# A change to a kernel

A Trainium2 kernel in raw Bass. Each change is traced through the code before it is run; then its result is given, and at the end why.

## The inputs

From the reference program:

~~~python
D_MODEL = 1024
BATCH = 1
SEQ = 128
DEPTH = 1
DEC_BATCH = 1
DEC_SEQ = 1024
PAST_LEN = 128
GRID_W = 64
EPS = 1e-6
NEG_INF = -1e30
NA_HEADS = 6
NA_DIM = 64
NA_WIDTH = NA_HEADS * NA_DIM
NA_ROWS = 8
NA_COLS = 16
NA_QBLOCK = 16
NA_KBLOCK = 32
RPB_ROWS = 2 * NA_ROWS - 1
RPB_COLS = 2 * NA_COLS - 1
CTX_QBLOCK = 128
ML_HEADS = 4
ML_DIM = 96
ML_WIDTH = ML_HEADS * ML_DIM
ML_CHUNK = 64
ML_FORGET_BIAS = 3.0
POOL_WINDOWS = (2, 4, 8, 16)
POOL_GROUPS = 4
POOL_DIM = 64
POOL_WIDTH = POOL_GROUPS * POOL_DIM
MIX_WIDTH = NA_WIDTH + ML_WIDTH + POOL_WIDTH
N_GATE_COLS = 4 * ML_HEADS
IN_COLS = 3 * NA_WIDTH + 4 * ML_WIDTH + N_GATE_COLS + POOL_WIDTH
N_EXPERTS = 16
N_EXPERT_GROUPS = 4
EXPERTS_PER_GROUP = N_EXPERTS // N_EXPERT_GROUPS
TOP_K = 2
D_EXPERT = 512
ADA_DIM = 6 * D_MODEL
kernel_name = 'hybrid_na_mlstm_pool_moe_diffusion_step'
~~~

The reference program's inputs, by name, type and shape:

~~~text
x_prompt: float32 [1, 128, 1024]
x_sample: float32 [1, 1024, 1024]
cache_k_attn: float32 [1, 1, 128, 6, 64]
cache_v_attn: float32 [1, 1, 128, 6, 64]
state_mlstm_C: float32 [1, 1, 2, 4, 96, 96]
state_mlstm_n: float32 [1, 1, 2, 4, 96]
state_mlstm_m: float32 [1, 1, 2, 4]
c: float32 [1, 1024]
c_ctx: float32 [1024]
w_ada: float32 [1, 1024, 6144]
b_ada: float32 [1, 6144]
norm1: float32 [1, 1024]
w_in: float32 [1, 1024, 2960]
b_in: float32 [1, 2960]
rpb: float32 [1, 6, 15, 31]
ml_norm: float32 [1, 384]
w_pool: float32 [1, 4, 64, 64]
pool_scale: float32 [1, 256]
w_out: float32 [1, 1024, 1024]
norm2: float32 [1, 1024]
w_router: float32 [1024, 16]
b_router: float32 [16]
w_gate: float32 [1, 16, 1024, 512]
w_up: float32 [1, 16, 1024, 512]
w_down: float32 [1, 16, 512, 1024]
final_norm: float32 [1024]
~~~

## The kernel

This version passes the check below. Parts that the changes do not touch are left out, as marked.

~~~python
from contextlib import ExitStack
import numpy as np
import concourse.bass as bass
from concourse import mybir
F32 = mybir.dt.float32
U32 = mybir.dt.uint32
I32 = mybir.dt.int32
ALU = mybir.AluOpType
ACT = mybir.ActivationFunctionType
AX = mybir.AxisListType
P = 128
D = 1024
KD = D // P
LAT, CTX = 1024, 128
TOK = LAT + CTX
NT = TOK // P
# ... lines 17 to 19 left out
BANK = 512
SB_COLUMNS = 52992
HEADS, HD = 6, 64
# ... lines 23 to 30 left out
MH, MD = 4, 96
# ... lines 32 to 36 left out
N_GATES = 16
C_QA, C_KA, C_VA = 0, AW, 2 * AW
C_QB = 3 * AW
C_KB, C_VB, C_OB, C_TAIL = C_QB + MW, C_QB + 2 * MW, C_QB + 3 * MW, C_QB + 4 * MW
TAIL = N_GATES + PW
NE, EG, EPG, DF = 16, 4, 4, 512
# ... lines 43 to 47 left out
MAX_CHUNKS = (2 * TOK - NE) // CHUNK + NE
MIN_CHUNKS = 2 * TOK // CHUNK
CHUNKS = MAX_CHUNKS + 2
# ... lines 51 to 54 left out
        self.engine, self.sem, self.n = engine, sem, 0
# ... lines 56 to 61 left out
    def link(self, instruction):
        self.add(instruction)
        self.settle()
# ... lines 65 to 67 left out
    def take(self, shape, rows=P):
        n = int(np.prod(shape))
        a = self.tensor[0:rows, self.at:self.at + n]
        self.at += n
        self.high = max(self.high, self.at)
        assert self.at <= self.columns, (self.at, self.columns)
        if len(shape) == 2:
            a = a.rearrange("p (a b) -> p a b", a=shape[0])
        if len(shape) == 3:
            a = a.rearrange("p (a b c) -> p a b c", a=shape[0], b=shape[1])
        return a
def bc(ap, shape):
    return ap.to_broadcast(list(shape))
def program(nc, x_all, cache_k, cache_v, state_C, state_n, state_m, c_both, w_ada, b_ada, norm1, w_in, b_in,
            rpb_pad, ml_norm, w_pool, pool_scale, w_out, norm2, w_router, b_router, w_gate, w_up, w_down,
            final_norm, k_ident, k_upper, k_sel, k_scanmask, k_reset, k_winmask, k_band, k_chunk_ids, k_token_ids,
            y_all, out_k, out_v, out_C, out_n, out_m):
    ctx = ExitStack()
    with ctx, nc.allow_non_contiguous_dma(reason="biases, states and modulation inputs as columns"):
        sb = ctx.enter_context(nc.sbuf_tensor("sb", [P, SB_COLUMNS], F32))
        ps = ctx.enter_context(nc.psum_tensor("ps", [P, 8 * BANK], F32))
        ar = Arena(sb, SB_COLUMNS)
        def sem(name):
            return ctx.enter_context(nc.semaphore(name))
        def bank(n, cols=BANK, at=0):
            return ps[:, n * BANK + at:n * BANK + at + cols]
# ... lines 94 to 96 left out
        slot_token = nc.dram_tensor("slot_token", [SLOTS, 1], I32, kind="Internal").ap()
        slot_y = nc.dram_tensor("slot_y", [SLOTS, D], F32, kind="Internal").ap()
        ident = ar.take([P])
        gate = [ar.take([NT]) for _ in range(2)]
        slot = [ar.take([NT]) for _ in range(2)]
# ... lines 102 to 108 stand in the diff
        slots_zeroed = sem("slots_zeroed")
        out_stored = sem("out_stored")
        stored = [0]
        ar.columns -= NT * MW
        og = sb[:, ar.columns:ar.columns + NT * MW].rearrange("p (t n) -> p t n", t=NT)
        start_h = ar.at
# ... lines 115 to 121 stand in the diff
        ada = [ar.take([KD, BANK]) for _ in range(2)]
        brow = ar.take([6 * D])
        nrow = ar.take([2, D])
# ... lines 125 to 135 left out
        squares, mean_ready, guess_ready = sem("n1_squares"), sem("n1_mean"), sem("n1_guess")
        MOD_BLOCKS, EARLY_BLOCKS, AHEAD = 6 * D // BANK, 2 * D // BANK, 2
        ada_src = w_ada.rearrange("(k p) n -> p k n", p=P)
        def load_ada(sp, n):
            if n >= 2:
                sp.wait_ge(mod_mm, n - 1)
            sp.dma_start(ada[n % 2], ada_src[:, :, n * BANK:(n + 1) * BANK]).then_inc(ada_loaded[n % 2], 16)
# ... lines 143 to 150 left out
        def read_ada(dve, n):
            dve.wait_ge(mod_mm, n + 1)
            cols_n = slice(n * BANK, (n + 1) * BANK)
            nc.vector.tensor_tensor(mrow[0:2, cols_n], bank(2 + n % 2)[0:2], brow[0:2, cols_n], ALU.add).then_inc(mod_evac, 1)
        def scale_ada(part, v):
            row = mrow[0:2, part * D:(part + 1) * D]
# ... lines 157 to 162 stand in the diff
        with nc.Block() as block:
            @block.sync
            def _(sp):
                for v in range(2):
                    sp.dma_start(cc[:, v, :], c_both[v].rearrange("(k p) -> p k", p=P)).then_inc(c_ready, 16)
                sp.dma_start(brow[0:2], bass.AP(b_ada.tensor, 0, [[0, 2], [1, 6 * D]])).then_inc(c_ready, 16)
                for v, n in enumerate((norm1, norm2)):
                    sp.dma_start(nrow[0:2, v], bass.AP(n.tensor, 0, [[0, 2], [1, D]])).then_inc(c_ready, 16)
                for n in range(EARLY_BLOCKS + AHEAD):
                    load_ada(sp, n)
                sp.wait_ge(mod_ready, 1)
                sp.dma_start(mod_rows[:, 0:2 * D], mrow[0:2, 0:2 * D]).then_inc(mod_stored, 16)
                sp.wait_ge(mod_stored, 16)
            @block.scalar
            def _(act):
                st = Steps(act, act_mod)
                act.dma_start(ident, k_ident).then_inc(const_ready, 16)
                act.wait_ge(c_ready, 16 * 5)
                nc.scalar.activation(ce, cc, ACT.Exp, scale=-1.0).then_inc(silu_exp, 1)
# ... lines 182 to 186 left out
                for t in range(NT):
                    if t:
                        st.settle()
                    st.add(nc.scalar.activation(sq_junk, x_res[:, t, :], ACT.Square, accum_out=ss[:, t:t + 1]))
# ... lines 191 to 198 stand in the diff
                st = Steps(dve, dve_mod)
                dve.wait_ge(silu_exp, 1)
                st.link(nc.vector.tensor_scalar(ce, ce, 1.0, None, ALU.add))
                st.link(nc.vector.reciprocal(ce, ce))
# ... lines 203 to 208 left out
                nc.vector.tensor_scalar(ss, ss, 1.0 / D, EPS, ALU.mult, ALU.add).then_inc(mean_ready, 1)
                dve.wait_ge(guess_ready, 1)
                newton(st, y0, nt1, ss)
            @block.tensor
            def _(pe):
                pe.wait_ge(silu_done, 1)
                for n in range(EARLY_BLOCKS):
                    multiply_ada(pe, n)
        def mod_row(part):
            return bass.AP(mod_rows.tensor, part * D, [[0, P], [6 * D, 2], [1, D]])
        def side(t):
            return 1 if t == CTX_TILE else 0
# ... lines 221 to 223 left out
        def norm_stage(tag, x, rinv, rows_of, nat, outT, sp_more=None, pe_more=None, dve_more=None, dve_last=None, pool_more=None, pe_first=None, dve_first=None, rows=None):
# ... lines 225 to 234 left out
            with nc.Block() as block:
                @block.sync
                def _(sp):
                    if not rows:
                        load_rows_of((scale_row, shift_row), rows_of, sp, row_loaded)
                    if sp_more:
                        sp_more(sp)
                @block.scalar
                def _(act):
                    for t in range(NT):
                        act.wait_ge(turned, t + 1)
                        for half in range(2):
                            ins = nc.scalar.activation(
                                outT[:, 4 * half:4 * half + 4, t * P:(t + 1) * P],
                                bank(4 * (t % 2) + half).rearrange("p (k t) -> p k t", k=4), ACT.Copy)
                        ins.then_inc(copied, 1)
                @block.gpsimd
                def _(pool):
                    if pool_more:
                        pool_more(pool, nat_ready)
# ... lines 255 to 290 left out
        def rest_sp(sp):
            for n in range(FROM, MOD_BLOCKS):
                load_ada(sp, n)
            sp.dma_start(rpb_rows, bass.AP(rpb_pad.tensor, 0, [[PADW, HEADS * RPB_R], [0, GRID_W], [1, PADW]])).then_inc(mod_stored, 16)
# ... lines 295 to 317 left out
        ar.at = mark_h
# ... lines 319 to 348 left out
        with nc.Block() as block:
            @block.sync
            def _(sp):
                src = w_in.rearrange("(k p) n -> p k n", p=P)
                sp.dma_start(mln, bass.AP(ml_norm.tensor, 0, [[0, P], [1, MW]])).then_inc(bias_loaded, 16)
                sp.dma_start(bias_a, b_in[0:2 * AW].rearrange("(b p) -> p b", p=P)).then_inc(bias_loaded, 16)
                sp.dma_start(bias_b[0:MD], b_in[C_QB:C_QB + 2 * MW].rearrange("(b p) -> p b", p=MD)).then_inc(bias_loaded, 16)
                for c0, at in ofs.items():
                    n = TAIL if c0 == C_TAIL else MW
                    sp.dma_start(bias_row[:, at:at + n], bass.AP(b_in.tensor, c0, [[0, P], [1, n]])).then_inc(bias_loaded, 16)
# ... lines 359 to 386 left out
            def _(pool):
                nc.gpsimd.memset(zero_tile, 0.0).then_inc(zero_ready, 1)
                nc.gpsimd.memset(qaT, 0.0).then_inc(sig_in, 1)
                nc.gpsimd.memset(vb, 1.0).then_inc(sig_in, 1)
                nc.gpsimd.memset(gi, 0.0).then_inc(sig_in, 1)
                nc.gpsimd.memset(gf, 0.0).then_inc(sig_in, 1)
                pool.wait_ge(zero_ready, 1)
                pool.dma_start(slot_token.rearrange("(p c) o -> p (c o)", p=P), zero_tile[:, 0:N_SLOT_TILES].bitcast(I32)).then_inc(slots_zeroed, 16)
                with pool.Fori(MIN_TILES, N_SLOT_TILES) as j:
                    pool.dma_start(slot_y[bass.ds(j * P, P), :], zero_tile).then_inc(slots_zeroed, 16)
                pool.wait_ge(slots_zeroed, 16 * (1 + N_SLOT_TILES - MIN_TILES))
            @block.scalar
            def _(act):
                act.wait_ge(proj_evac, last_of[1] + 1)
                nc.scalar.activation(og, og, ACT.Exp, scale=-1.0).then_inc(sig_exp, 1)
            @block.vector
            def _(dve):
# ... lines 404 to 406 left out
                for i, (g, b, m, t0, tn) in enumerate(units):
# ... lines 408 to 410 left out
                    if groups[g][0] == "T":
                        if c0 < C_VA:
                            dst, bias = (qaT if c0 == C_QA else kaT), bias_a[:, (c0 // P) + b:(c0 // P) + b + 1]
                            scale = HD ** -0.5 if c0 == C_QA else 1.0
                        else:
                            col = (0 if c0 == C_QB else MH) + b
                            dst, bias = (qbT if c0 == C_QB else kbT), bias_b[0:MD, col:col + 1]
                            scale = float(MD) ** -0.5 if c0 == C_QB else 1.0
                        if c0 == C_QA:
                            for half in range(2):
                                rows = slice(HD * half, HD * half + HD)
                                ins = nc.vector.tensor_scalar(qaT[rows, 2 * b + half, t0:t0 + tn], p[rows, 0:tn], bias[rows],
                                                              scale, ALU.add, ALU.mult)
                        else:
                            ins = nc.vector.tensor_scalar(dst[0:m, b, t0:t0 + tn], p[0:m, 0:tn], bias, scale, ALU.add, ALU.mult)
                    else:
                        row = bias_row[:, ofs[c0]:ofs[c0] + m]
                        if c0 == C_VA:
                            ins = nc.vector.tensor_tensor(va[:, b, :], p[:, 0:m], row, ALU.add)
                        elif c0 == C_VB:
                            ins = nc.vector.tensor_tensor(vb[:, b, :, 0:MD], p[:, 0:m].rearrange("p (h d) -> p h d", h=MH),
                                                          row.rearrange("p (h d) -> p h d", h=MH), ALU.add)
                        elif c0 == C_OB:
                            ins = nc.vector.tensor_tensor(og[:, b, :], p[:, 0:m], row, ALU.add)
                        else:
# ... lines 436 to 440 left out
                            ins = nc.vector.tensor_tensor(pin[:, b, :], p[:, N_GATES:TAIL], row[:, N_GATES:TAIL], ALU.add)
                    ins.then_inc(proj_evac, 1)
# ... lines 443 to 449 left out
        ar.at = start_h
        mix = ar.take([NT, D])
        ar.at = after_proj
# ... lines 453 to 464 left out
        def load_table(sp, h):
            for half in range(2):
                for s0, n, dr in ((0, EDGE_SLOTS, 1 - half), (EDGE_SLOTS, INNER_ROWS, 3 - half)):
                    src = bass.AP(rpb_rows.tensor, (h * RPB_R + dr) * GRID_W * PADW + GRID_W - 1,
                                  [[PADW - 1, GRID_W], [GRID_W * PADW, n], [1, GRID_W]])
                    sp.dma_start(tab[h % 2][GRID_W * half:GRID_W * (half + 1), s0:s0 + n, :], src).then_inc(tab_in[h % 2], 16)
# ... lines 471 to 480 left out
        with nc.Block() as block:
            @block.sync
            def _(sp):
                sp.dma_start(band, k_band).then_inc(pool_in, 16)
                sp.dma_start(wp[0:PD], w_pool.rearrange("g c e -> c g e")).then_inc(pool_in, 16)
                sp.dma_start(ps_row, bass.AP(pool_scale.tensor, 0, [[0, P], [1, PW]])).then_inc(pool_in, 16)
                sp.dma_start(ck, cache_k).then_inc(att_in, 16)
                sp.dma_start(cv, cache_v).then_inc(att_in, 16)
                sp.dma_start(winmask, k_winmask).then_inc(att_in, 16)
                load_table(sp, 0)
# ... lines 491 to 513 left out
            def _(act):
                for t in range(NT):
                    act.wait_ge(pool_mm, t + 1)
                    if t >= 2:
                        act.wait_ge(pool_y, t - 1)
                    nc.scalar.activation(pT[t % 2][0:PD], bank(t % 2)[0:PD].rearrange("p (g t) -> p g t", g=PG),
                                         ACT.Copy).then_inc(pool_cp, 1)
            @block.vector
            def _(dve):
                for t in range(NT):
                    dve.wait_ge(pool_y, t + 1)
                    nc.vector.tensor_tensor(mix[:, t, AW + MW:D], bank(2 + t % 2)[:, 0:PW], ps_row, ALU.mult).then_inc(pool_out, 1)
        ar.at = mark
        ar.at = after_attention_in
        SW_ = INNER_ROWS * GRID_W + P
        sc = [ar.take([SW_]) for _ in range(2)]
        ar.at = after_proj
# ... lines 531 to 534 left out
        ar.at = att_high
# ... lines 536 to 550 left out
        with nc.Block() as block:
# ... lines 552 to 565 left out
            def _(pool):
                pool.wait_ge(att_in, 48)
                for h in range(HEADS):
                    pool.wait_ge(tab_in[h % 2], 64 * (h // 2 + 1))
                    nc.gpsimd.tensor_tensor(tab[h % 2], tab[h % 2], winmask, ALU.add).then_inc(tab_ready, 1)
# ... lines 571 to 575 left out
            def _(pe):
# ... lines 577 to 583 left out
                def score(i):
# ... lines 585 to 596 left out
                    nc.tensor.matmul(bank(base + 1)[:, n - BANK:n - BANK + P], q, ckT[:, h // 2, :], start=True, stop=True).then_inc(s_mm, 1)
# ... lines 598 to 629 left out
            def _(act):
                for i, u in enumerate(att):
# ... lines 632 to 641 left out
                    nc.scalar.activation(pt[i % 2][:, 0:c, :], bank(4)[:, 0:c * P].rearrange("p (j t) -> p j t", j=c), ACT.Copy).then_inc(p_cp_act, 1)
            @block.vector
            def _(dve):
# ... lines 645 to 648 left out
                def bias_and_max(i):
# ... lines 650 to 658 left out
                    if n:
                        ins = nc.vector.tensor_tensor_reduce(
# ... lines 661 to 692 left out
        ar.at = after_mlstm_in
# ... lines 694 to 700 left out
        ar.columns = ar_top.at
# ... lines 702 to 710 left out
        with nc.Block() as block:
            @block.sync
            def _(sp):
                sp.dma_start(selm, k_sel).then_inc(g_in, 16)
                sp.dma_start(reset[0:64], k_reset).then_inc(g_in, 16)
                sp.wait_ge(ml_gates, 1)
                for way in range(2):
                    sp.dma_start(m0[32 * way:32 * way + MH], state_m[way, :, None]).then_inc(g_in, 16)
                sp.wait_ge(ml_gates, 8)
                sp.dma_start(out_m[0, :, None], mT[0:MH, TOK - 1:TOK]).then_inc(out_stored, 16)
                sp.dma_start(out_m[1, :, None], mT[32:32 + MH, LAT:LAT + 1]).then_inc(out_stored, 16)
                stored[0] += 32
                sp.wait_ge(out_stored, stored[0])
# ... lines 724 to 757 left out
            def _(act):
# ... lines 759 to 761 left out
                nc.scalar.activation(w1[0:64], w1[0:64], ACT.Ln, bias=1.0).then_inc(f_exp, 1)
                for h in range(MH):
                    act.wait_ge(kq_mm, h + 1)
                    nc.scalar.activation(sw[:, h], ps[:, 4 * (h % 2) * BANK:4 * (h % 2) * BANK + TOK].rearrange("p (c t) -> p c t", c=NT),
                                         ACT.Copy).then_inc(kq_cp, 1)
                for t in range(NT):
                    act.wait_ge(kn_turned, t + 1)
                    nc.scalar.activation(knat[:, t, :], bank(3 + 4 * (t % 2))[:, 0:MW], ACT.Copy).then_inc(kn_cp, 1)
                act.wait_ge(a_rdy, 1)
                nc.scalar.activation(w1[0:64], w1[0:64], ACT.Exp).then_inc(e_rdy, 1)
                nc.scalar.activation(w2[0:64], w2[0:64], ACT.Exp).then_inc(e_rdy, 1)
                nc.scalar.activation(gfT[0:64], mT[0:64], ACT.Exp, scale=-1.0).then_inc(e_rdy, 1)
            @block.vector
            def _(dve):
# ... lines 776 to 779 left out
                nc.vector.tensor_copy(giT[0:64], ps[0:64, 0:TOK]).then_inc(g_copied, 1)
                nc.vector.tensor_copy(gfT[0:64], ps[0:64, 4 * BANK:4 * BANK + TOK]).then_inc(g_copied, 1)
# ... lines 782 to 818 left out
        ar.at = keep
# ... lines 820 to 830 left out
        with nc.Block() as block:
            @block.sync
            def _(sp):
                sp.dma_start(scanmask, k_scanmask).then_inc(sm_in, 16)
                for way in range(2):
                    sp.dma_start(cs[0:MD, MH * way:MH * way + MH, 0:MD], state_C[way].rearrange("h d e -> d h e")).then_inc(c_in, 16)
                    sp.dma_start(cs[0:MD, MH * way:MH * way + MH, MD], state_n[way].rearrange("h d -> d h")).then_inc(c_in, 16)
            @block.gpsimd
            def _(pool):
                pool.wait_ge(sm_in, 16)
                for n, r in enumerate(row_order):
                    way, h = divmod(r, MH)
                    if n >= 2:
                        pool.wait_ge(ew_add, n - 1)
                    nc.gpsimd.tensor_tensor(am[n % 2], bc(scanmask[:, way:way + 1, :], (P, NT, P)),
                                            bc(cols[:, :, 0, 32 * way + h:32 * way + h + 1], (P, NT, P)), ALU.add).then_inc(am_rdy, 1)
            @block.tensor
            def _(pe):
                for n, r in enumerate(row_order):
                    if n >= 2:
                        pe.wait_ge(ew_add, n - 1)
                    for t0, tn in ((0, 512), (512, 512), (1024, 128)):
                        at = 4 * (n % 2) * BANK + t0
                        last = nc.tensor.matmul(ps[:, at:at + tn], selm[:, r, :], r1[:, t0:t0 + tn], start=True, stop=True)
                    last.then_inc(bc_mm, 1)
            @block.scalar
            def _(act):
                for n in range(8):
                    act.wait_ge(ew_add, n + 1)
                    nc.scalar.activation(ew[n % 2], ew[n % 2], ACT.Exp).then_inc(ew_exp, 1)
            @block.vector
            def _(dve):
# ... lines 863 to 870 left out
                for n, r in enumerate(row_order):
# ... lines 872 to 877 left out
        ar.at = keep_s
# ... lines 879 to 886 left out
        wo_at = max(ar.at + NT * MH * 3, mark_h + 2 * NT * D + 4 * D)
        assert wo_at + KD * BANK <= ar.columns
# ... lines 889 to 895 stand in the diff
        order = [(CTX_TILE, 0), (CTX_TILE, 1)]
        for c in range(8):
            order += [(c, 0), (7 - c, 1)]
        hb = mix[:, :, AW:AW + MW]
        def whole_after(t):
            return 1 + max(i for i, (u, _) in enumerate(order) if u == t)
        with nc.Block() as block:
            @block.sync
            def _(sp):
                sp.dma_start(wo[0], wo_src[:, :, 0:BANK]).then_inc(wo_in[0], 16)
                sp.wait_ge(c_ctx_rdy, 2)
                for way in range(2):
                    sp.dma_start(out_C[way].rearrange("h d e -> d h e"), cctx[0:MD, MH * way:MH * way + MH, 0:MD]).then_inc(out_stored, 16)
                    sp.dma_start(out_n[way].rearrange("h d -> d h"), cctx[0:MD, MH * way:MH * way + MH, MD]).then_inc(out_stored, 16)
                stored[0] += 64
                sp.wait_ge(out_stored, stored[0])
            @block.gpsimd
            def _(pool):
                for i, (t, way) in enumerate(order):
                    if i >= KW_RING:
                        pool.wait_ge(sc_mm, i - KW_RING + 1)
                    nc.gpsimd.tensor_tensor(kw[i % KW_RING].rearrange("p (h d) -> p h d", h=MH),
                                            knat[:, t, :].rearrange("p (h d) -> p h d", h=MH),
                                            bc(cols[:, t, 3, 32 * way:32 * way + MH][:, :, None], (P, MH, MD)), ALU.mult).then_inc(kw_rdy, 1)
            @block.tensor
            def _(pe):
                pe.wait_ge(c_in, 64)
                for i, (t, way) in enumerate(order):
# ... lines 924 to 936 left out
            def _(act):
                st = Steps(act, act_scan)
                for t in sorted(range(NT), key=whole_after):
                    act.wait_ge(sc_used, whole_after(t))
                    for h in range(MH):
# ... lines 942 to 949 stand in the diff
                dve.wait_ge(c_in, 64)
                p4 = lambda n, rows=P: bank(n)[0:rows, 0:MH * MA].rearrange("p (h e) -> p h e", h=MH)
                for i, (t, way) in enumerate(order):
# ... lines 953 to 967 left out
                    st.link(nc.vector.reciprocal(dn, dn))
# ... lines 969 to 974 left out
                        nc.vector.tensor_tensor(dst, dst, num[:, :, 0:MD], ALU.add).then_inc(sc_used, 1)
                dve.wait_ge(sc_used, len(order))
# ... lines 977 to 985 stand in the diff
        h2 = ar.take([NT, D])
        after_x1 = ar.at
        n2_rows = (ar.take([2, D]), ar.take([2, D]))
        after_rows = ar.at
        ar.at = wo_at + 2 * KD * BANK
# ... lines 991 to 997 left out
        sq2, mean2, guess2 = sem("n2_squares"), sem("n2_mean"), sem("n2_guess")
        with nc.Block() as block:
            @block.sync
            def _(sp):
                sp.dma_start(wo[1], wo_src[:, :, BANK:2 * BANK]).then_inc(wo_in[1], 16)
                sp.dma_start(g1, mod_row(2)).then_inc(o_in, 16)
                sp.wait_ge(wo_in[1], 16)
                for t in range(NT):
                    sp.dma_start(x1[:, t, :], x_all[t * P:(t + 1) * P, :]).then_inc(ox_in, 16)
                load_rows_of(n2_rows, (3, 4), sp, n2_rows_in)
            @block.tensor
            def _(pe):
# ... lines 1010 to 1018 left out
                for t in range(NT):
# ... lines 1020 to 1024 left out
                    for half in range(2):
                        if t == 0:
                            pe.wait_ge(wo_in[half], 16)
# ... lines 1028 to 1032 left out
            def _(act):
                st = Steps(act, act_o)
                def square(t):
# ... lines 1036 to 1038 left out
                    st.add(nc.scalar.activation(sq_junk, x1[:, t, :], ACT.Square, accum_out=ss2[:, t:t + 1]))
                for t in range(NT):
# ... lines 1041 to 1043 left out
                    for half in range(2):
                        ins = nc.scalar.activation(mt[t % 2][:, 4 * half:4 * half + 4, :], bank(2 * (t % 2) + half).rearrange("p (k t) -> p k t", k=4), ACT.Copy)
                    ins.then_inc(o_cp, 1)
                    if t:
                        square(t - 1)
                square(NT - 1)
# ... lines 1050 to 1057 stand in the diff
                def norm_gate(t):
                    h4 = hb[:, t, :].rearrange("p (h d) -> p h d", h=MH)
                    st.link(nc.vector.tensor_tensor(h4, h4, bc(ysb[:, MH * t:MH * t + MH][:, :, None], (P, MH, MD)), ALU.mult))
# ... lines 1061 to 1065 left out
                for t in range(NT):
# ... lines 1067 to 1069 left out
                    for half in range(2):
                        hs = slice(half * BANK, (half + 1) * BANK)
                        st.link(nc.vector.tensor_tensor(h2[:, t, hs], bank(4 + 2 * (t % 2) + half), g1[:, side(t), hs], ALU.mult))
                        nc.vector.tensor_tensor(x1[:, t, hs], x1[:, t, hs], h2[:, t, hs], ALU.add).then_inc(o_add, 1)
                dve.wait_ge(sq2, 1)
                nc.vector.tensor_scalar(ss2, ss2, 1.0 / D, EPS, ALU.mult, ALU.add).then_inc(mean2, 1)
                dve.wait_ge(guess2, 1)
                newton(st, y2, t2, ss2)
        ar.at = after_rows
        h2T = mix.rearrange("p t d -> p (t d)").rearrange("p (k t) -> p k t", k=KD)
        wr = ar.take([KD, NE])
        lgT = ar.take([TOK])
        lgT_mm, lgT_cp = sem("logits_mm"), sem("logits_copied")
        def router_dve(dve):
# ... lines 1084 to 1089 stand in the diff
        half_cols = 3 * KD * DF
        halves = sb[:, moe_w:moe_w + 2 * half_cols].rearrange("p (s n) -> p s n", s=2)
        w_even, w_odd = halves[:, 1, :], halves[:, 0, :]
        gu_ld, d_ld = [sem(f"gate_up_in{s}") for s in range(2)], [sem(f"down_in{s}") for s in range(2)]
        def load_gate_up(sp, dst, e, s):
            for n, w in enumerate((w_gate, w_up)):
                sp.dma_start(dst[:, n * KD * DF:(n + 1) * KD * DF].rearrange("p (k f) -> p k f", k=KD),
                             w[e].rearrange("(k p) n -> p k n", p=P)).then_inc(gu_ld[s], 16)
        def load_down(sp, dst, e, s):
            for n in range(2):
# ... lines 1100 to 1110 stand in the diff
            for t0, t1 in ((0, 4), (4, 8), (8, 9)):
                if t == min(t1, NT - 1):
                    pe.wait_ge(copied, t1)
                    n = (t1 - t0) * P
                    for k in range(KD):
                        last = nc.tensor.matmul(bank((2, 3, 6)[t0 // 4])[0:NE, 0:n], wr[:, k, :],
                                                h2T[:, k, t0 * P:t1 * P], start=(k == 0), stop=(k == KD - 1))
                    last.then_inc(lgT_mm, 1)
            if t == NT - 1:
                pe.wait_ge(lgT_cp, 3)
                for u in range(NT):
                    last = nc.tensor.transpose(bank(7)[:, u * NE:(u + 1) * NE], lgT[0:NE, u * P:(u + 1) * P], ident[0:NE, 0:NE])
# ... lines 1123 to 1125 left out
            for t in range(NT):
                pool.wait_ge(nat_ready, t + 1)
                pool.dma_start(h2_rows[t * P:(t + 1) * P, :], h2[:, t, :]).then_inc(h2_stored, 16)
# ... lines 1129 to 1136 stand in the diff
        gs, gr = ar.take([NT * EG]), ar.take([NT * EG])
        gcmp = ar.take([NT * EG * EG])
        base_ = ar.take([NT, NE])
        tot = ar.take([NT, NE])
        cnt, ntl, cum, off = (ar.take([NE]) for _ in range(4))
        s12, rden = ar.take([3, NT]), ar.take([NT])
        nch, cumch, start_ch, tile_base, pair_base = (ar.take([NE]) for _ in range(5))
# ... lines 1144 to 1158 stand in the diff
                pe.wait_ge(both_rdy, 1)
                nc.tensor.matmul(bank(1)[:, 0:NEt], upper, both, start=True, stop=True)
                nc.tensor.matmul(bank(3)[:, 0:NEt], ones, both, start=True, stop=True).then_inc(pos_mm, 1)
            @block.scalar
            def _(act):
                act.wait_ge(r_mm, 1)
                nc.scalar.activation(lg, bank(7)[:, 0:NEt], ACT.Exp, scale=-1.0).then_inc(r_exp, 1)
            @block.gpsimd
            def _(pool):
                pool.wait_ge(slot_rdy, 1)
                for t in range(NT):
                    for n in range(2):
                        pool.indirect_dma_start(slot_token, bass.IndirectOffsetOnAxis(slot[n].bitcast(U32)[:, t:t + 1], 0),
                                                tok_ids[:, t:t + 1], None).then_inc(scattered, 16)
                pool.wait_ge(scattered, 16 * 2 * NT)
                pool.wait_ge(h2_stored, 16 * NT)
            @block.vector
            def _(dve):
                st = Steps(dve, dve_r)
# ... lines 1178 to 1182 left out
                dve.wait_ge(r_in, 64)
                dve.wait_ge(r_exp, 1)
# ... lines 1185 to 1210 left out
                v.tensor_tensor(both, oh1, oh2, ALU.add).then_inc(both_rdy, 1)
                dve.wait_ge(pos_mm, 1)
# ... lines 1213 to 1230 left out
                nc.vector.memset(ones[:, 0:1], 1.0).then_inc(slot_rdy, 1)
# ... lines 1232 to 1241 left out
                dve.wait_ge(slot_rdy, 1)
# ... lines 1243 to 1266 left out
        ar.at = after_x1 - NT * D
        ar.at = start_h
# ... lines 1269 to 1274 left out
        ar.at = mark_h + NT * D
        g2 = ar.take([2, D])
# ... lines 1277 to 1295 left out
        with nc.Block() as block:
            @block.sync
            def _(sp):
# ... lines 1299 to 1301 left out
                sp.dma_start(g2, mod_row(5)).then_inc(f_in, 16)
                sp.dma_start(fn, bass.AP(final_norm.tensor, 0, [[0, P], [1, D]])).then_inc(f_in, 16)
# ... lines 1304 to 1312 left out
            def _(pool):
                def load_ids(i, tile):
                    for s in range(2):
                        pool.dma_start(row_ids[:, s:s + 1], slot_token[bass.ds((tile + s) * P, P), :]).then_inc(ids_ld, 16)
                    pool.wait_ge(ids_ld, 32 * i + 32)
                def load_rows():
                    for s in range(2):
                        pool.indirect_dma_start(xs[s], None, h2_rows, bass.IndirectOffsetOnAxis(row_ids[:, s:s + 1].bitcast(U32), 0)).then_inc(x_ld, 16)
                def store_y(n, tile):
                    for s in range(2):
                        pool.wait_ge(y_rdy[s], n)
                        pool.dma_start(slot_y[bass.ds((tile + s) * P, P), :], yo[s]).then_inc(y_st[s], 16)
# ... lines 1325 to 1343 left out
            def _(pe):
# ... lines 1345 to 1354 left out
                def chunk(i, first, w, cols_n, n_even, n_odd):
                    pe.wait_ge(gu_ld[0], n_even * 32)
                    pe.wait_ge(gu_ld[1], n_odd * 32 + 16)
# ... lines 1358 to 1368 left out
                    pe.wait_ge(d_ld[0], n_even * 32)
                    pe.wait_ge(d_ld[1], n_odd * 32 + 16)
# ... lines 1371 to 1420 left out
            def _(act):
                def copy_x(i):
                    act.wait_ge(x_turned, i + 1)
                    for s in range(2):
                        for half in range(2):
                            ins = nc.scalar.activation(xT[:, 4 * half:4 * half + 4, s * P:(s + 1) * P],
                                                       bank(4 + 2 * s + half).rearrange("p (k t) -> p k t", k=4), ACT.Copy)
                        ins.then_inc(x_cp, 1)
                def turn(i, first):
                    for f in range(KF):
# ... lines 1431 to 1433 left out
                        nc.scalar.activation(ge[f % 2], bank(f % 2)[:, 0:CHUNK], ACT.Exp, scale=-1.0).then_inc(g_exp, 1)
# ... lines 1435 to 1438 left out
                    for half in range(2):
                        ins = nc.scalar.activation(yo[1][:, half * BANK:(half + 1) * BANK], bank(6 + half), ACT.Copy)
                    ins.then_inc(y_rdy[1], 1)
# ... lines 1442 to 1444 left out
            def _(dve):
                def silu(i, f, first):
                    j = 4 * i + f
                    g, up = bank(f % 2)[:, 0:CHUNK], bank(f % 2)[:, CHUNK:2 * CHUNK]
                    def link(ins, n):
                        ins.then_inc(g_dve, 1)
                        dve.wait_ge(g_dve, 3 * j + n)
# ... lines 1452 to 1458 left out
                def turn(i, first):
# ... lines 1460 to 1470 left out
                    for half in range(2):
                        ins = nc.vector.tensor_copy(yo[0][:, half * BANK:(half + 1) * BANK], bank(4 + half))
                    ins.then_inc(y_rdy[0], 1)
                over_chunks(dve, turn)
        ar.at = after_x1
        assert mark_h + NT * D + 3 * D <= ar.at
# ... lines 1477 to 1490 stand in the diff
                    sp.wait_ge(z_out, t + 1)
                    sp.dma_start(y_all[t * P:(t + 1) * P, :], z[t % 2]).then_inc(y_stored[t % 2], 16)
                for s in range(2):
                    sp.wait_ge(y_stored[s], 16 * ((NT + 1 - s) // 2))
                sp.wait_ge(out_stored, stored[0])
            @block.gpsimd
# ... lines 1497 to 1533 stand in the diff
                    dve.wait_ge(z_sq, n + 1)
                    v.tensor_scalar(fs[:, 0, b], fs[:, 0, b], 1.0 / D, EPS, ALU.mult, ALU.add).then_inc(z_mean, 1)
                def finish(n):
                    b = slice(BATCH * n, BATCH * (n + 1))
                    dve.wait_ge(z_guess, n + 1)
                    newton(st, fs[:, 2, b], fs[:, 3, b], fs[:, 0, b])
                    for t in range(BATCH * n, BATCH * (n + 1)):
                        if t >= 2:
                            dve.wait_ge(y_stored[t % 2], 16 * (t // 2))
                        v.scalar_tensor_tensor(out=z[t % 2], in0=x1[:, t, :], scalar=fs[:, 2, t:t + 1], in1=fn, op0=ALU.mult, op1=ALU.mult).then_inc(z_out, 1)
# ... lines 1544 to 1554 left out
def constants():
    f = np.float32
    ident = np.eye(P, dtype=f)
    upper = np.triu(np.ones((P, P), f), 1)
# ... lines 1559 to 1592 left out
def kernel(**inputs):
# ... lines 1594 to 1596 left out
    ins = {
# ... lines 1598 to 1619 left out
~~~

## The check

Each version is built for the chip and then run in the instruction-level simulator with its race detector on. The run must end, and the outputs must be finite and agree with the reference within bounds. A version can fail by a data race, a semaphore race, a deadlock, NaN or inf, wrong values, a read of memory that it has not written, or a refusal by the build. The simulator fills memory that was never written with NaN and refuses most reads of bytes that still belong to an earlier tile. The race detector takes semaphore waits and drains, with what follows from them, as order. Queue order serves between TensorE's matmuls and transposes, except in the row-tile case below; on another engine it does not order a compute instruction's write after an earlier compute instruction's read, whatever the distance. It also counts as data races, when nothing orders them, two engines on one PSUM bank and 32-partition quadrant, reads included; two matmuls from different row tiles of one tiling mode into one bank and quadrant; and two Pool instructions in which different Q7 cores both read or both write the same 16 partitions, the cores being counted from each operand's start partition. A wait on an engine's compute instruction covers its earlier compute instructions. Most reads of SBUF or PSUM bytes last written under another tensor's name are refused, padding included.

## Change 1, to the kernel above

~~~diff
--- before.py
+++ after.py
@@ -102,7 +102,7 @@
         chunk_tab = ar.take([2 * CHUNKS + 1 + NE]).bitcast(I32)
         tile_of, code_of = (chunk_tab[:, n * CHUNKS:(n + 1) * CHUNKS] for n in range(2))
         n_chunks, last_chunk = chunk_tab[:, 2 * CHUNKS:2 * CHUNKS + 1], chunk_tab[:, 2 * CHUNKS + 1:]
-        ss2, ln2, y2, t2 = (ar.take([NT]) for _ in range(4))
+        ss2, y2, t2 = (ar.take([NT]) for _ in range(3))
         ysb = ar.take([NT * MH])
         const_ready = sem("const_ready")
         zero_ready = sem("zero_ready")
@@ -115,7 +115,7 @@
         ar.take([KD, TOK])
         mark_h = ar.at
         x_res = ar.take([NT, D])
-        ss, lnv, y0, nt1 = (ar.take([NT]) for _ in range(4))
+        ss, y0, nt1 = (ar.take([NT]) for _ in range(3))
         sq_junk = ar.take([D])
         cc = ar.take([2, KD])
         ce = ar.take([2, KD])
@@ -157,6 +157,7 @@
             nc.vector.scalar_tensor_tensor(out=row, in0=row, scalar=1.0, in1=nrow[0:2, v],
                                            op0=ALU.add, op1=ALU.mult).then_inc(mod_ready, 1)
         def newton(st, y, t, ms):
+            st.link(nc.vector.reciprocal(y, y))
             st.link(nc.vector.tensor_tensor(t, y, y, ALU.mult))
             st.link(nc.vector.scalar_tensor_tensor(out=t, in0=t, scalar=-0.5, in1=ms, op0=ALU.mult, op1=ALU.mult))
             st.link(nc.vector.scalar_tensor_tensor(out=y, in0=t, scalar=1.5, in1=y, op0=ALU.add, op1=ALU.mult))
@@ -191,8 +192,7 @@
                 st.settle()
                 nc.scalar.activation(sq_junk[:, 0:1], ss[:, 0:1], ACT.Square).then_inc(squares, 1)
                 act.wait_ge(mean_ready, 1)
-                st.link(nc.scalar.activation(lnv, ss, ACT.Ln))
-                nc.scalar.activation(y0, lnv, ACT.Exp, scale=-0.5).then_inc(guess_ready, 1)
+                nc.scalar.activation(y0, ss, ACT.Sqrt).then_inc(guess_ready, 1)
                 act.wait_ge(const_ready, 16)
             @block.vector
             def _(dve):
@@ -889,7 +889,7 @@
         wo = [sb[:, wo_at + n * KD * BANK:wo_at + (n + 1) * KD * BANK].rearrange("p (k n) -> p k n", k=KD) for n in range(2)]
         wo_src = w_out.rearrange("(k p) n -> p k n", p=P)
         wo_in = [sem("wo_in0"), sem("wo_in1")]
-        ssb, lnb, tb = (ar.take([NT * MH]) for _ in range(3))
+        ssb, tb = (ar.take([NT * MH]) for _ in range(2))
         sc_mm, sc_used, c_new, hb_mean, hb_guess, hb_sq, c_ctx_rdy, kw_rdy = (sem(n) for n in (
             "scan_mm", "scan_used", "state_new", "hb_mean", "hb_guess", "hb_squares", "ctx_state_ready", "keys_weighted"))
         dve_scan, act_scan = sem("dve_scan"), sem("act_scan")
@@ -942,8 +942,7 @@
                         st.link(nc.scalar.activation(sq, hb[:, t, h * MD:(h + 1) * MD], ACT.Square, accum_out=ssb[:, MH * t + h:MH * t + h + 1]))
                 nc.scalar.activation(sq[:, 0:1], ssb[:, 0:1], ACT.Square).then_inc(hb_sq, 1)
                 act.wait_ge(hb_mean, 1)
-                st.link(nc.scalar.activation(lnb, ssb, ACT.Ln))
-                nc.scalar.activation(ysb, lnb, ACT.Exp, scale=-0.5).then_inc(hb_guess, 1)
+                nc.scalar.activation(ysb, ssb, ACT.Sqrt).then_inc(hb_guess, 1)
             @block.vector
             def _(dve):
                 st = Steps(dve, dve_scan)
@@ -977,9 +976,7 @@
                 dve.wait_ge(hb_sq, 1)
                 nc.vector.tensor_scalar(ssb, ssb, 1.0 / MD, EPS, ALU.mult, ALU.add).then_inc(hb_mean, 1)
                 dve.wait_ge(hb_guess, 1)
-                st.link(nc.vector.tensor_tensor(tb, ysb, ysb, ALU.mult))
-                st.link(nc.vector.scalar_tensor_tensor(out=tb, in0=tb, scalar=-0.5, in1=ssb, op0=ALU.mult, op1=ALU.mult))
-                st.link(nc.vector.scalar_tensor_tensor(out=ysb, in0=tb, scalar=1.5, in1=ysb, op0=ALU.add, op1=ALU.mult))
+                newton(st, ysb, tb, ssb)
         ar.at = mark_h
         ar.columns = SB_COLUMNS - NT * MW
         x1 = ar.take([NT, D])
@@ -1050,8 +1047,7 @@
                 st.settle()
                 nc.scalar.activation(sq_junk[:, 0:1], ss2[:, 0:1], ACT.Square).then_inc(sq2, 1)
                 act.wait_ge(mean2, 1)
-                st.link(nc.scalar.activation(ln2, ss2, ACT.Ln))
-                nc.scalar.activation(y2, ln2, ACT.Exp, scale=-0.5).then_inc(guess2, 1)
+                nc.scalar.activation(y2, ss2, ACT.Sqrt).then_inc(guess2, 1)
             @block.vector
             def _(dve):
                 st = Steps(dve, dve_o)
@@ -1084,6 +1080,9 @@
             for n, (t0, t1) in enumerate(((0, 4), (4, 8), (8, 9))):
                 dve.wait_ge(lgT_mm, n + 1)
                 nc.vector.tensor_copy(lgT[0:NE, t0 * P:t1 * P], bank((2, 3, 6)[n])[0:NE, 0:(t1 - t0) * P]).then_inc(lgT_cp, 1)
+        upper, ones = ar.take([P]), ar.take([P])
+        brr, cids, tok_f, tok_ids = ar.take([NE]), ar.take([CHUNKS]), ar.take([NT]), ar.take([NT]).bitcast(I32)
+        r_in = sem("router_in")
         router_mark = ar.at
         wr_in, r_mm, moe_w = sem("router_weights_in"), sem("router_mm"), SB_COLUMNS - 2 * 3 * KD * DF
         assert moe_w + 3 * KD * DF >= ar.at + 4 * D
@@ -1100,11 +1099,17 @@
                 sp.dma_start(dst[:, (2 * KD + n * KD // 2) * DF:(2 * KD + (n + 1) * KD // 2) * DF].rearrange("p (k f) -> p k f", k=KF // 2),
                              w_down[e].rearrange("(k p) n -> p k n", p=P)[:, n * KF // 2:(n + 1) * KF // 2]).then_inc(d_ld[s], 16)
         def router_sp(sp):
+            sp.dma_start(upper, k_upper).then_inc(r_in, 16)
+            sp.dma_start(brr, bass.AP(b_router.tensor, 0, [[0, P], [1, NE]])).then_inc(r_in, 16)
+            sp.dma_start(cids, bass.AP(k_chunk_ids.tensor, 0, [[0, P], [1, CHUNKS]])).then_inc(r_in, 16)
+            sp.dma_start(tok_f, k_token_ids).then_inc(r_in, 16)
+            sp.dma_start(w_odd[:, half_cols - 8:half_cols - 4], k_ident[:, 0:4]).then_inc(gu_ld[1], 16)
+            sp.dma_start(w_odd[:, half_cols - 4:half_cols], k_ident[:, 0:4]).then_inc(d_ld[1], 16)
             sp.dma_start(wr, w_router.rearrange("(k p) n -> p k n", p=P)).then_inc(wr_in, 16)
             load_gate_up(sp, w_even, 0, 0)
             load_down(sp, w_even, 0, 0)
-            sp.dma_start(w_odd[:, half_cols - 8:half_cols - 4], k_ident[:, 0:4]).then_inc(gu_ld[1], 16)
-            sp.dma_start(w_odd[:, half_cols - 4:half_cols], k_ident[:, 0:4]).then_inc(d_ld[1], 16)
+            sp.wait_ge(gu_ld[1], 16)
+            sp.wait_ge(d_ld[1], 16)
         def router_pe(pe, t, copied):
             if t == 0:
                 pe.wait_ge(wr_in, 16)
@@ -1129,8 +1134,6 @@
         norm_stage("n2_", x1, y2, (3, 4), h2, h2T, router_sp, router_pe, dve_last=router_dve, pool_more=store_h2,
                    rows=(n2_rows, n2_rows_in))
         ar.at = router_mark
-        upper, ones = ar.take([P]), ar.take([P])
-        brr, cids, tok_f, tok_ids = ar.take([NE]), ar.take([CHUNKS]), ar.take([NT]), ar.take([NT]).bitcast(I32)
         NEt = NT * NE
         lg, sco, sel, cmpb = ar.take([NEt]), ar.take([NEt]), ar.take([NEt]), ar.take([NEt * EPG])
         rank, oh1, oh2, tmp, both, sl = (ar.take([NEt]) for _ in range(6))
@@ -1144,15 +1147,9 @@
         ended, begun, picked = (ar.take([CHUNKS, NE]) for _ in range(3))
         cf, ef, valid = (ar.take([CHUNKS]) for _ in range(3))
         assert ar.at <= moe_w + half_cols
-        r_in, r_exp, both_rdy, pos_mm, slot_rdy, scattered, dve_r = (sem(n) for n in (
-            "router_in", "router_exp", "picked", "position_mm", "slot_ready", "scattered", "dve_router"))
+        r_exp, both_rdy, pos_mm, slot_rdy, scattered, dve_r = (sem(n) for n in (
+            "router_exp", "picked", "position_mm", "slot_ready", "scattered", "dve_router"))
         with nc.Block() as block:
-            @block.sync
-            def _(sp):
-                sp.dma_start(upper, k_upper).then_inc(r_in, 16)
-                sp.dma_start(brr, bass.AP(b_router.tensor, 0, [[0, P], [1, NE]])).then_inc(r_in, 16)
-                sp.dma_start(cids, bass.AP(k_chunk_ids.tensor, 0, [[0, P], [1, CHUNKS]])).then_inc(r_in, 16)
-                sp.dma_start(tok_f, k_token_ids).then_inc(r_in, 16)
             @block.tensor
             def _(pe):
                 pe.wait_ge(r_in, 64)
@@ -1477,14 +1474,34 @@
         Y_RING = 6
         BATCH = 3
         ya, yb = ([ar.take([D]) for _ in range(Y_RING)] for _ in range(2))
+        yg = [ar.take([D]) for _ in range(2)]
         z = [ar.take([D]) for _ in range(2)]
         junk = ar.take([D])
         fs = ar.take([4, NT])
-        ya_scaled, z_rdy, z_sq, z_mean, z_guess, z_out, dve_f, act_f = (sem(n) for n in (
-            "first_rows_gated", "z_ready", "z_squares", "z_mean", "z_guess", "z_out", "dve_final", "act_final"))
+        diag_rdy, mixed, z_rdy, z_sq, z_mean, z_guess, z_out, dve_f, act_f = (sem(n) for n in (
+            "gate_diagonals_ready", "rows_mixed", "z_ready", "z_squares", "z_mean", "z_guess", "z_out", "dve_final", "act_final"))
         y_in = [sem(f"rows_in{s}") for s in range(Y_RING)]
         y_stored = [sem("y_out0"), sem("y_out1")]
+        diag = [ar.take([2, P]) for _ in range(2)]
+        def gate_diagonals(act, t):
+            if t >= 2:
+                act.wait_ge(mixed, t - 1)
+            for n in range(2):
+                ins = nc.scalar.activation(diag[t % 2][:, n, :], ident, ACT.Copy, scale=gate[n][:, t:t + 1])
+            ins.then_inc(diag_rdy, 1)
         with nc.Block() as block:
+            @block.tensor
+            def _(pe):
+                for t in range(NT):
+                    pe.wait_ge(diag_rdy, t + 1)
+                    pe.wait_ge(y_in[t % Y_RING], 32 * (t // Y_RING + 1))
+                    if t >= 2:
+                        pe.wait_ge(z_rdy, t - 1)
+                    for half in range(2):
+                        for n, y in enumerate((ya, yb)):
+                            last = nc.tensor.matmul(bank(2 * (t % 2) + half), diag[t % 2][:, n, :], y[t % Y_RING][:, half * BANK:(half + 1) * BANK],
+                                                    start=(n == 0), stop=(n == 1))
+                    last.then_inc(mixed, 1)
             @block.sync
             def _(sp):
                 for t in range(NT):
@@ -1497,37 +1514,34 @@
             def _(pool):
                 for t in range(NT):
                     if t >= Y_RING:
-                        pool.wait_ge(z_rdy, t - Y_RING + 1)
+                        pool.wait_ge(mixed, t - Y_RING + 1)
                     for n, y in enumerate((ya, yb)):
                         pool.indirect_dma_start(y[t % Y_RING], None, slot_y, bass.IndirectOffsetOnAxis(slot[n].bitcast(U32)[:, t:t + 1], 0)).then_inc(y_in[t % Y_RING], 16)
             @block.scalar
             def _(act):
                 st = Steps(act, act_f)
-                def gate_first(t):
-                    act.wait_ge(y_in[t % Y_RING], 32 * (t // Y_RING + 1))
-                    nc.scalar.activation(ya[t % Y_RING], ya[t % Y_RING], ACT.Copy, scale=gate[0][:, t:t + 1]).then_inc(ya_scaled, 1)
                 for t in range(2):
-                    gate_first(t)
+                    gate_diagonals(act, t)
                 for t in range(NT):
                     if t + 2 < NT:
-                        gate_first(t + 2)
+                        gate_diagonals(act, t + 2)
                     act.wait_ge(z_rdy, t + 1)
                     st.link(nc.scalar.activation(junk, x1[:, t, :], ACT.Square, accum_out=fs[:, 0, t:t + 1]))
                     if t % BATCH == BATCH - 1:
                         b = slice(t - BATCH + 1, t + 1)
                         nc.scalar.activation(junk[:, 0:1], fs[:, 0, t:t + 1], ACT.Square).then_inc(z_sq, 1)
                         act.wait_ge(z_mean, t // BATCH + 1)
-                        st.link(nc.scalar.activation(fs[:, 1, b], fs[:, 0, b], ACT.Ln))
-                        nc.scalar.activation(fs[:, 2, b], fs[:, 1, b], ACT.Exp, scale=-0.5).then_inc(z_guess, 1)
+                        nc.scalar.activation(fs[:, 2, b], fs[:, 0, b], ACT.Sqrt).then_inc(z_guess, 1)
             @block.vector
             def _(dve):
                 st = Steps(dve, dve_f)
                 v = nc.vector
                 def combine(t):
-                    y = yb[t % Y_RING]
-                    dve.wait_ge(ya_scaled, t + 1)
-                    st.link(v.scalar_tensor_tensor(out=y, in0=y, scalar=gate[1][:, t:t + 1], in1=ya[t % Y_RING], op0=ALU.mult, op1=ALU.add))
-                    st.link(v.tensor_tensor(y, y, g2[:, side(t), :], ALU.mult))
+                    y = yg[t % 2]
+                    dve.wait_ge(mixed, t + 1)
+                    if t >= 2:
+                        dve.wait_ge(z_rdy, t - 1)
+                    st.link(v.tensor_tensor(y, ps[:, 2 * (t % 2) * BANK:2 * (t % 2) * BANK + D], g2[:, side(t), :], ALU.mult))
                     v.tensor_tensor(x1[:, t, :], y, x1[:, t, :], ALU.add).then_inc(z_rdy, 1)
                 def mean(n):
                     b = slice(BATCH * n, BATCH * (n + 1))
~~~

### Trace

1. Hunks in order.
- Persistent area: `ln2` goes, so everything after it moves down 9 columns.
- n1 temporaries: `lnv` goes.
- `newton` gains a leading `reciprocal(y, y)`.
- n1, scan, n2 and final: Ln followed by Exp becomes one `Sqrt` into `y0`, `ysb`, `y2`, `fs[:, 2, b]`. `lnb` goes, and the scan calls `newton(st, ysb, tb, ssb)`.
- Router: `upper, ones, brr, cids, tok_f, tok_ids` and `r_in` are taken before `router_mark`. Their four loads move into `router_sp`, the two `w_odd` marker loads move earlier, and waits on `gu_ld[1]`, `d_ld[1]` are added.
- Router block: its sync part goes, and `r_in` leaves the semaphore list.
- Final block: `yg`, `diag`, `diag_rdy`, `mixed` and a PE part on banks 0-3 are new. `gate_first` becomes `gate_diagonals`. Pool recycles on `mixed`, and `combine` reads PSUM.

2. Does the mathematics hold? ms is the mean plus EPS and is positive. `Sqrt` gives s, the reciprocal gives 1/s, t = y², then t = -0.5·t·ms, and y = (t+1.5)·y. That is one Newton step for rsqrt from a close guess. The Trainium skill's page on ScalarE activation LUTs advises a square root and VectorE's reciprocal in place of Rsqrt, and reports a small measured sqrt error. The step refines it further. All four callers now supply s rather than 1/s: n1, scan, n2, final. No printed caller still passes a reciprocal.

3. Is the in-place reciprocal ordered? In n1, DVE passes `dve.wait_ge(guess_ready, 1)`, which sits on the Sqrt instruction, and then `st.link` settles each op before the next. The scan waits `hb_guess`, n2 waits `guess2`, and the final waits `z_guess` at n+1. `ssb` was written by DVE before `hb_mean`, and ACT read it after that wait, so the chain orders DVE's later read as well. The removed links to `lnv`, `lnb`, `ln2` protected only those buffers. Closed.

4. Router space, with start_h near 290 on the printed takes (CHUNK assumed 256): mark_h is about 9500 and after_rows about 32020. `wr` 128 and `lgT` 1152 bring it to about 33300. The moved takes add 128+128+16+26+9+9 = 316, giving about 33620. The assertion wants at most 52992-24576+12288-4096 = 36608. That leaves nearly 3000 columns, about 12 KB. The later temporaries begin at the same address as before relative to the area, since the same takes only changed sides of `router_mark`.

5. Who else touches the new `upper` bytes during the n2 norm block? That address lay under `wo[0]`, read by PE in the earlier block, which has ended. The norm stage's own temporaries start at the advanced `ar.at`, above the moved arrays. `n2_rows`, still being loaded, ends at after_rows. `ones` and `tok_ids` get no DMA and are first used in the router block. No shared bytes.

6. Do readers still wait for the moved loads? PE has `pe.wait_ge(r_in, 64)` and DVE `dve.wait_ge(r_in, 64)`. Four loads of 16 make 64 exactly, so no subset can satisfy the wait. `r_in` is created before `router_sp` is called. Lines 1178-1182 are left out ahead of the DVE wait; nothing printed reads earlier.

7. The added `sp.wait_ge(gu_ld[1], 16)` and `d_ld[1]`: each has exactly one earlier increment of 16, issued just above on the same queue, so both end. PE later expects `n_odd * 32 + 16`, still that one marker plus two loads per odd expert. Columns 40696-40704 lie above the router temporaries, whose sum reaches about 37500.

8. Final block, operands. `diag[t % 2][:, n, :]` is fp32 [128,128], `y` half is [128,512], output one 2 KiB bank. diag.T @ y gives gate·y per row, and the second matmul with start=False accumulates the other expert. Each bank gets n=0 then n=1 before the next bank is opened, so the clearing of bits by the first touches no open group. Zeros of the diagonal multiply other rows: could one be NaN? Every row of `ya` and `yb` is a gathered slot of a real token, and the former code used all of those rows too, so none is unwritten. `ident` was loaded at the start and ACT waited `const_ready` at 16. `gate` comes from an earlier block.

9. PE by hand. t=0: `diag_rdy`≥1, `y_in[0]`≥32, banks 0,1, mixed=1. t=1: `diag_rdy`≥2, `y_in[1]`≥32, banks 2,3, mixed=2. t=2: also z_rdy≥1 before banks 0,1. `combine(0)` settles its PSUM read through `st.link` before the add that raises z_rdy, so both the overwrite and the engine collision are excluded. t=8: `y_in[2]`≥64, z_rdy≥7, which is combine(6), the last user of banks 0,1. While DVE reads one pair, PE writes the other.

10. Pool's ring: t=6 waits mixed≥1, meaning PE has passed its wait on `y_in[0]`≥32 and finished reading `ya[0]`, `yb[0]`. t=8 waits mixed≥3. The increments of two generations on one semaphore cannot mix. `yb` is no longer written by DVE, so z_rdy need not guard it.

11. Diagonals: t=2 waits mixed≥1 before rewriting `diag[0]`; t=8 waits mixed≥7, tile 6. The increment is on the second activation, and a wait covers the first too.

12. Could the engines deadlock? ACT: diag 0, 1; trip 0: diag 2 (mixed≥1), z_rdy≥1; trip 2: diag 4 (mixed≥3), z_rdy≥3, then z_mean≥1. mixed 3 needs z_rdy≥1 and diag 2, both earlier. Trip 6: diag 8 needs mixed≥7, which needs z_rdy≥5. While ACT stands at z_mean, diagonals through t+2 exist, as many as `ya_scaled` formerly offered. Tile 4's PE work needs only combine(2). The DVE loop order in 1544-1554 is left out; whatever lead it takes had the same limit before. No cycle shows.

13. `combine` on DVE: one PSUM input across two banks, one SBUF input, output SBUF. The skill's advanced details page allows one instruction to read several PSUM banks, and only one tensor input is in PSUM. `yg[0]` at t=2 is rewritten after z_rdy≥1, which follows the add that read it; t=8 waits ≥7. Within a trip the link orders write before read.

14. Final space: after_x1 about 27930, plus 12288 rings, 2048 `yg`, 2048 `z`, 1024 `junk`, 36, 512 `diag` reaches about 45890, below 49536. `x1`, `g2`, `fn` lie below by the assertion. Nearly all of the bytes lie in old weight halves, whose gate and up loads share `gu_ld` and were waited for by their chunks as far as printed.

15. Weighing: no fault was met. The riskiest new access is DVE's PSUM read in `combine` against PE's reuse of the pair, closed by `pe.wait_ge(z_rdy, t - 1)` together with the link inside `combine`. What remains is unseen uses of removed names and the unseen DVE loop. The forecast is a pass.

Verdict before the run: it passes the check (chance of passing: 88 in 100).

### Result

The version passed the check.

## Why change 1 passed

A near version failed with a data race:

~~~text
RaceCondition: Single-core race (core 0)
WRITE(sb) without proper synchronization with prior op WRITE(sb) that updates gate_up_in1 to 16, but this WRITE only waited on gate_up_in1 >= 0. Both are SDMA packets (numbered per (queue, engine) ring, over the whole run, in the order their producers registered them): prior is packets on HWDGE queue of SP (qSPDynamicHW) engines 0,1,2,3,4,5,6,7,8,9,10,11,12,13,14,15 (#107 on engine 0); current is packets on HWDGE queue of SP (qSPDynamicHW) engines 0,1,2,3,4,5,6,7,8,9,10,11,12,13,14,15 (#112 on engine 0): same ring (engine 0), but no packet from #107 up to (not including) #112 carries DMB or WB [cut]
[cut]
~~~

From that version to this one (the hunks that bear on the fault; 9 others are left out):

~~~diff
--- before.py
+++ after.py
@@ -1108,9 +1104,11 @@
             sp.dma_start(cids, bass.AP(k_chunk_ids.tensor, 0, [[0, P], [1, CHUNKS]])).then_inc(r_in, 16)
             sp.dma_start(tok_f, k_token_ids).then_inc(r_in, 16)
+            sp.dma_start(w_odd[:, half_cols - 8:half_cols - 4], k_ident[:, 0:4]).then_inc(gu_ld[1], 16)
+            sp.dma_start(w_odd[:, half_cols - 4:half_cols], k_ident[:, 0:4]).then_inc(d_ld[1], 16)
             sp.dma_start(wr, w_router.rearrange("(k p) n -> p k n", p=P)).then_inc(wr_in, 16)
             load_gate_up(sp, w_even, 0, 0)
             load_down(sp, w_even, 0, 0)
-            sp.dma_start(w_odd[:, half_cols - 8:half_cols - 4], k_ident[:, 0:4]).then_inc(gu_ld[1], 16)
-            sp.dma_start(w_odd[:, half_cols - 4:half_cols], k_ident[:, 0:4]).then_inc(d_ld[1], 16)
+            sp.wait_ge(gu_ld[1], 16)
+            sp.wait_ge(d_ld[1], 16)
         def router_pe(pe, t, copied):
             if t == 0:
~~~

The easiest place to break is the last eight columns of `w_odd`. Two small marker loads write them, and `load_down` for an odd half later writes up to column 3·KD·DF = 12288 = `half_cols`, over both markers. The rule comes from the DMA skill page: DMAs on one ring are not ordered, and the completion semaphore is the order.

In the near version the markers were the last SP loads of `router_sp`, with no wait behind them. Its message names a write that raises `gate_up_in1` to 16 and a later SP write that waited only for `gate_up_in1 >= 0`. The first is the `gu_ld[1]` marker. The second is likely the second DMA of the first `load_down` into `w_odd`, whose issuing lines are left out. This version adds `sp.wait_ge(gu_ld[1], 16)` and `sp.wait_ge(d_ld[1], 16)`, and moves the markers ahead of `wr` and the even loads.

The kernel before the change also had the markers last in `router_sp`, without waits. There the four `r_in` loads followed on SP, and PE and DVE waited for 64. By the DMA page a semaphore increment lands after every earlier write of that engine, so those waits likely covered the markers. Moving the `r_in` loads ahead took that cover away. Whether the move of the markers alone would have been enough is not run.

On a chip. No chip run of this version is shown, and a pass in the simulator leaves that open.

The trace in hindsight. The forecast was right. Step 7 came nearest: it saw the two added waits, but checked only that they end, the later count `n_odd * 32 + 16`, and that router temporaries stay below 40696. It never asked which later load rewrites those eight columns, nor what the removed sync part had covered, so the real risk was left open. Steps 8 to 13 do close the new PE, PSUM and ring accesses. The recounts agree: 316 moved columns, 36608 as limit, about 37500 and 45890 as tops. Steps 12 and 14 leaned on the unseen DVE loop and chunk code; the pass settles both for the simulator.

To carry over. When loads on a DMA queue are moved ahead of others or their block is removed, check whether a wait on them was also what showed earlier loads on that ring complete, and who next writes those bytes.
